# A change to a kernel

A Trainium2 kernel in raw Bass. Each change is traced through the code before it is run; then its result is given, and at the end why.

## The inputs

From the reference program:

~~~python
D_MODEL = 1024
BATCH = 1
SEQ = 256
DEPTH = 2
N_MIXERS = 3
Q_BLOCK = 128
ROPE_THETA = 500000.0
EPS = 1e-6
MAX_POS_OFFSET = 4096
SB_HEADS = 8
SB_HEAD_DIM = D_MODEL // SB_HEADS
MLA_HEADS = 8
MLA_Q_LORA = 256
MLA_KV_LORA = 128
MLA_NOPE_DIM = 128
MLA_ROPE_DIM = 64
MLA_V_DIM = D_MODEL // MLA_HEADS
DSA_HEADS = 8
DSA_KV_HEADS = 2
DSA_HEAD_DIM = 128
DSA_ROT_DIM = DSA_HEAD_DIM // 4
IDX_HEADS = 8
IDX_DIM = 64
IDX_ROT_DIM = IDX_DIM // 4
DSA_TOPK_MAX = 256
DSA_IN_WIDTH = (DSA_HEADS * DSA_HEAD_DIM + 2 * DSA_KV_HEADS * DSA_HEAD_DIM
                + IDX_HEADS * IDX_DIM + IDX_DIM + IDX_HEADS)
D_FF = 2816
N_EXPERTS = 8
TOP_K = 2
D_FF_EXPERT = 1408
kernel_name = 'hybrid_sb_mla_dsa_moe_adaln'
_drawn_inputs = setup_inputs
def setup_inputs(seed: int = 0) -> dict:
    key = jax.random.key(seed)
    keys = iter(jax.random.split(key, 40))
    def nrm(shape, scale):
        return jax.random.normal(next(keys), shape, jnp.float32) * scale
    def gain(shape):
        return 1.0 + nrm(shape, 0.02)
    d = D_MODEL
    n_a, n_b, n_c = _n_layers_of(N_MIXERS, 0), _n_layers_of(N_MIXERS, 1), _n_layers_of(N_MIXERS, 2)
    n_dense, n_moe = _n_layers_of(2, 0), _n_layers_of(2, 1)
    x = nrm((BATCH, SEQ, d), 1.0)
    c = nrm((BATCH, d), 1.0)
    offset = jax.random.randint(next(keys), (BATCH, 1), 0, MAX_POS_OFFSET, dtype=jnp.int32)
    positions = offset + jnp.arange(SEQ, dtype=jnp.int32)[None, :]
    return {
        'x': x,
        'c': c,
        'positions': positions,
        'ada_w': nrm((DEPTH, d, 6 * d), 0.5 * d ** -0.5),
        'ada_b': nrm((DEPTH, 6 * d), 0.02),
        'norm_g': gain((DEPTH, 4, d)),
        'sb_w_in': nrm((n_a, d, 3 * SB_HEADS * SB_HEAD_DIM), d ** -0.5),
        'sb_w_out': nrm((n_a, SB_HEADS * SB_HEAD_DIM, d), (SB_HEADS * SB_HEAD_DIM) ** -0.5),
        'mla_w_in': nrm((n_b, d, MLA_Q_LORA + MLA_KV_LORA + MLA_ROPE_DIM), d ** -0.5),
        'mla_g_q': gain((n_b, MLA_Q_LORA)),
        'mla_w_q_up': nrm((n_b, MLA_Q_LORA, MLA_HEADS * (MLA_NOPE_DIM + MLA_ROPE_DIM)), MLA_Q_LORA ** -0.5),
        'mla_g_kv': gain((n_b, MLA_KV_LORA)),
        'mla_w_kv_up': nrm((n_b, MLA_KV_LORA, MLA_HEADS * (MLA_NOPE_DIM + MLA_V_DIM)), MLA_KV_LORA ** -0.5),
        'mla_w_out': nrm((n_b, MLA_HEADS * MLA_V_DIM, d), (MLA_HEADS * MLA_V_DIM) ** -0.5),
        'dsa_w_in': nrm((n_c, d, DSA_IN_WIDTH), d ** -0.5),
        'dsa_g_kidx': gain((n_c, IDX_DIM)),
        'dsa_w_out': nrm((n_c, DSA_HEADS * DSA_HEAD_DIM, d), (DSA_HEADS * DSA_HEAD_DIM) ** -0.5),
        'ffn_w_gu': nrm((n_dense, d, 2 * D_FF), d ** -0.5),
        'ffn_w_down': nrm((n_dense, D_FF, d), D_FF ** -0.5),
        'moe_w_router': nrm((n_moe, d, N_EXPERTS), d ** -0.5),
        'moe_b_router': nrm((n_moe, N_EXPERTS), 0.01),
        'moe_w_gu': nrm((n_moe, N_EXPERTS, d, 2 * D_FF_EXPERT), d ** -0.5),
        'moe_w_down': nrm((n_moe, N_EXPERTS, D_FF_EXPERT, d), D_FF_EXPERT ** -0.5),
    }
def setup_inputs(seed=0):
    import zlib
    import numpy as np
    out = dict(_drawn_inputs(seed))
    spreads = {}
    factors = {'mla_g_q': 5.632, 'mla_g_kv': 3.383, 'moe_b_router': 3.139}
    for name, (base, spread) in spreads.items():
        noise = np.random.default_rng([zlib.crc32(name.encode()), seed]).standard_normal(out[name].shape)
        drawn = base * np.exp(spread * noise) if base else spread * noise
        out[name] = __import__('jax').numpy.asarray(drawn.astype(out[name].dtype))
    for name, factor in factors.items():
        out[name] = (out[name] * factor).astype(out[name].dtype)
    return out
~~~

## The kernel

This version passes the check below. Parts that the changes do not touch are left out, as marked.

~~~python
from contextlib import ExitStack
import concourse.bass as bass
from concourse import mybir
F32 = mybir.dt.float32
F32R = mybir.dt.float32r
I32 = mybir.dt.int32
ALU = mybir.AluOpType
ACT = mybir.ActivationFunctionType
AX = mybir.AxisListType
P = 128
T = 256
TC = T // P
D = 1024
DC = D // P
# ... lines 15 to 21 left out
HR = ROPE // 2
# ... lines 23 to 28 left out
EW = (4, 4, 3)
# ... lines 30 to 45 left out
NROWS = 21
def trunk(nc, x_d, c_d, pos_d, ada_w, ada_b, norm_g, sb_w_in, sb_w_out, mla_w_in, mla_g_q, mla_w_q_up,
# ... lines 48 to 94 left out
    no_of = {m: n for n, m in weight_no.items()}
# ... lines 96 to 109 left out
        at = (a * EFC + f0[g]) * 512
# ... lines 111 to 119 left out
    with ctx:
        cursor = [(nc.sbuf_base + 63) // 32 * 32]
        def sb(name, shape, dt=F32, at=None):
            if at is None:
                at = cursor[0]
                cursor[0] += (4 * piece_elems(shape[1:]) + 31) // 32 * 32
            return nc.alloc_sbuf_tensor_at(name, shape, dt, offset=at)
# ... lines 127 to 131 left out
        xhat = sb("xhat", [P, TC, D])
# ... lines 133 to 137 left out
        ident = sb("ident", [P, P])
# ... lines 139 to 141 left out
        before = sb("before", [P, P])
        turn_half = sb("turn_half", [P, P])
        cols = sb("cols", [P, DC, NROWS])
# ... lines 145 to 153 left out
        rstd = sb("rstd", [P, 8, TC])
# ... lines 155 to 162 left out
        trig = sb("trig", [P, 2, TC, 4, HR])
# ... lines 164 to 182 left out
        blank = sb("blank", [P, D])
# ... lines 184 to 194 left out
        base = cursor[0]
# ... lines 196 to 204 left out
        neg_ge_r = sb("neg_ge_r", [P, P], F32R, at=base + 36864)
        neg_one_r = sb("neg_one_r", [P, P], F32R, at=base + 37376)
        gT_hi = sb("gT_hi", [P, FC, T], F32R, at=base)
# ... lines 208 to 214 stand in the diff
        qra = sb("qra", [P, 4, T], at=base + 15360)
        qrT = sb("qrT", [P, 4, T], at=base + 19456)
        vm = sb("vm", [P, TC, D], at=base + 23552)
# ... lines 218 to 263 left out
        NB = 3
# ... lines 265 to 269 left out
        ps = ctx.enter_context(nc.psum_tensor("ps", [P, 8, 512], F32))
        def sem(name):
            return ctx.enter_context(nc.semaphore(name))
        landed = [sem(f"landed{r}") for r in range(R)]
        s_x, s_rows, s_small, s_out = sem("s_x"), sem("s_rows"), sem("s_small"), sem("s_out")
        freed = sem("freed")
        hi_done = sem("hi_done")
# ... lines 277 to 289 left out
        gate_mm, gate_ok, bias_in = sem("gate_mm"), sem("gate_ok"), sem("bias_in")
        s_gain = [sem(f"s_gain{w}") for w in range(2)]
# ... lines 292 to 298 stand in the diff
        ev_qkv, v_c0 = sem("ev_qkv"), sem("v_c0")
        z_mm, ln_ok, sp_ok, sphi, splo = sem("z_mm"), sem("ln_ok"), sem("sp_ok"), sem("sphi"), sem("splo")
# ... lines 301 to 305 left out
        trig_a, trig_ok = sem("trig_a"), sem("trig_ok")
        trig_mm, trigT_ok = sem("trig_mm"), sem("trigT_ok")
# ... lines 308 to 321 left out
        s_blank = sem("s_blank")
# ... lines 323 to 351 left out
        def paired_piece(n, third, q):
# ... lines 353 to 355 left out
            half = slice(512 * (q // 4), 512 * (q // 4) + 512)
# ... lines 357 to 367 left out
        def _(sp):
# ... lines 369 to 373 left out
            for n, (_, _, src, shape) in enumerate(stream):
                if n >= R:
                    sp.wait_ge(freed, n - R + 1)
# ... lines 377 to 384 left out
            for rows_d in (x_rows, y_rows):
                sp.dma_start(rows_d.rearrange("(p v) n -> p v n", p=P),
                             blank[:, :].unsqueeze(1).broadcast_to([P, VISITS + 1, D])).then_inc(s_blank, 16)
            def visit_experts(lo, hi):
                with sp.Fori(lo, hi) as i:
                    for k in range(NK):
                        sp.wait_ge(freed, N0 + k - R + 1 + NK * i)
                        src, shape = expert_piece(i - lo, k)
# ... lines 393 to 399 left out
        def _(pool):
            pool.memset(ones[:, :], 1.0).then_inc(consts, 1)
            pool.memset(neg_one[:, :], -1.0).then_inc(consts, 1)
            pool.memset(blank[:, :], 0.0).then_inc(consts, 1)
            pool.memset(turn_half[:, :], 0.0).then_inc(consts, 1)
            pool.memset(ident[:, :], 0.0).then_inc(consts, 1)
# ... lines 406 to 409 left out
            pool.affine_select(out=ident[:, :], in_=ident[:, :], compare_op=ALU.not_equal, fill=1.0, base=0,
# ... lines 411 to 424 left out
            def gate_bias(n):
                l, w = gates[n]
                seg = 3 * w + 2
                pool.wait_ge(freed, ada_no[(l, seg // 2, DC - 1)] + 1)
# ... lines 429 to 437 left out
            for n in range(2):
                half = slice(ROPE * (1 - n), ROPE * (2 - n))
# ... lines 440 to 443 left out
            pool.wait_ge(s_blank, 32)
            pool.wait_ge(xhat_done, TC * 4)
            pool.wait_ge(row_ok, 1)
            for r in range(2):
                for c in range(TC):
                    n = TC * r + c
                    pool.indirect_dma_start(x_rows, bass.IndirectOffsetOnAxis(ap=row_in[:, n:n + 1], axis=0),
                                            xhat[:, c, :], None).then_inc(s_rows_x, 16)
# ... lines 452 to 473 left out
        def _(act):
# ... lines 475 to 481 left out
            def hi(m):
# ... lines 483 to 493 left out
                act.activation(split_of(m)[0][:, 0:cols_n], ring[n % R][:, 0:cols_n], ACT.Copy).then_inc(hi_done, 1)
# ... lines 495 to 537 left out
            def late_squares(i, q, b0, m, out):
                act.wait_ge(base_ok, i + 1)
                for c in range(TC):
# ... lines 541 to 548 left out
                    act.activation(rstd[:, q, c:c + 1], ssq[:, q, c:c + 1], ACT.Sqrt, scale=1.0 / D,
# ... lines 550 to 561 left out
            def copy_later_rows():
                for b in range(2):
                    act.wait_ge(tr_done, 3 + b)
                    act.activation(t32[:, 4 + 2 * b:6 + 2 * b, :].rearrange("p k t -> p (k t)"), ps[:, 6 + b, :], ACT.Copy)\
                        .then_inc(x47_ok, 1)
            def modulated_hi(v, b0=0, first_half=True, second_half=True):
# ... lines 568 to 578 left out
                def upper(k0, k1):
                    act.activation(hT_hi[:, k0:k1, :], t32[:, k0:k1, :], ACT.Copy).then_inc(hThi, 1)
# ... lines 581 to 609 left out
            def head_hi(g):
                act.wait_ge(pv_mm, g + 1)
                act.activation(hT_hi[:, 4 * g:4 * g + 4, :].rearrange("p h t -> p (h t)"),
                               ps[:, 2 * g:2 * g + 2, :].rearrange("p b n -> p (b n)"), ACT.Copy).then_inc(oT_hi, 1)
# ... lines 614 to 616 left out
            act.activation(cond[:, :], cols[:, :, COND_ROW], ACT.Silu).then_inc(cond_ok, 1)
# ... lines 618 to 624 left out
            for c in range(TC):
                act.wait_ge(rstd_done, c + 1)
                act.activation(xhat[:, c, :], x[:, c, :], ACT.Copy, scale=rstd[:, 0, c:c + 1]).then_inc(xhat_done, 1)
# ... lines 628 to 646 left out
            def stick_upper(g):
                act.wait_ge(z_mm, 2)
                act.wait_ge(sp_ok, g + 1)
                act.activation(stick_hi[g][:, :, :], stick[g][:, :, :], ACT.Copy).then_inc(sphi, 1)
# ... lines 651 to 655 left out
            for g in range(4):
# ... lines 657 to 660 left out
                for b in range(2):
                    act.activation(qkT[:, h + 2 * b:h + 2 * b + 2, s * T:(s + 1) * T],
                                   ps[:, 2 * g + b, :].rearrange("p (a t) -> p a t", a=2), ACT.Copy,
                                   scale=(float(P) ** -0.5 if s == 0 else 1.0)).then_inc(ev_qkv, 1)
                if g == 2:
                    act.wait_ge(trig_a, 1)
                    for r in range(4):
                        ins = act.activation(trig[:, :, :, r, :], ang[:, :, :, :], ACT.Sin)
                    ins.then_inc(trig_ok, 1)
# ... lines 670 to 688 left out
            warm(ACT.Sqrt)
            early_squares(0, 1, 4, M + 3, junk)
            hi(M + 5)
# ... lines 692 to 697 stand in the diff
                act.activation(gT_hi[:, 2 * j:2 * j + 2, :], hid[j % 2][:, :, :], ACT.Copy).then_inc(gThi, 1)
            for j in range(FG):
                hi(M + 2 * j + 2)
# ... lines 701 to 712 left out
                hi(M + d)
            hi(M + FG)
            warm(ACT.Sqrt)
# ... lines 716 to 723 stand in the diff
            act.activation(cT_hi[:, 0:2, :], cT[:, 0:2, :], ACT.Copy).then_inc(cThi, 1)
            act.activation(sq[:, 0:2, :].rearrange("p k t -> p (k t)"), ps[:, 0, :], ACT.Square).then_inc(sq_ok, 1)
            act.wait_ge(used, M + 2)
            act.activation(sq[:, 2, :], ps[:, 1, 0:T], ACT.Square).then_inc(sq_ok, 1)
            act.activation(kra[:, :], ps[:, 1, T:2 * T], ACT.Copy).then_inc(kra_ok, 1)
            hi(M + 3)
            act.wait_ge(qr_up, 1)
            for b in range(2):
                ins = act.activation(qra[:, 2 * b:2 * b + 2, :].rearrange("p k t -> p (k t)"), ps[:, 2 + b, :], ACT.Copy)
# ... lines 733 to 738 left out
            act.activation(cT_hi[:, 2, :], cT[:, 2, :], ACT.Copy).then_inc(cThi, 1)
            def bank_of_q(b):
# ... lines 741 to 744 left out
                act.activation(qnT[:, 2 * b:2 * b + 2, :].rearrange("p k t -> p (k t)"), ps[:, 4 + b, :], ACT.Copy)\
# ... lines 746 to 749 left out
            for j in range(2):
                act.wait_ge(k_up_mm, j + 1)
                act.activation(knT[:, 2 * j:2 * j + 2, :].rearrange("p k t -> p (k t)"), ps[:, 1 - j, :], ACT.Copy)\
                    .then_inc(kT_a, 1)
            for c in range(TC):
                act.wait_ge(v_mm, 2 * c + 1)
                act.activation(vm[:, c, 0:512], ps[:, 4 + 2 * c, :], ACT.Copy).then_inc(v_a, 1)
# ... lines 757 to 768 left out
            def turned(u):
                act.wait_ge(pT_mm, u + 1)
                g, a = divmod(2 * u, 4)
                act.activation(prob[g][:, a:a + 2, :, :].rearrange("p h b n -> p h (b n)"),
                               ps[:, 2 * u:2 * u + 2, 0:3 * P], ACT.Copy).then_inc(pT_a, 1)
            def pair_hi(u):
                act.wait_ge(pv_mm, 2 + u + 1)
                act.activation(hT_hi[:, 2 * u:2 * u + 2, :], ps[:, 2 * u:2 * u + 2, 0:T], ACT.Copy).then_inc(oT_hi, 1)
# ... lines 777 to 787 left out
            def x_turned(c):
                act.wait_ge(xr_mm, 2 * c + 1)
                act.activation(xT32[:, c, 0:4, :].rearrange("p k n -> p (k n)"), ps[:, 2 * c, :], ACT.Copy)\
                    .then_inc(xr_a, 1)
            def ehi(i, k, uses=None):
                wait_expert_piece(act, i, k)
                act.wait_ge(used, M0 + max(k - NB + 1, 0) + NK * i if uses is None else uses)
                n_c = piece_elems(expert_piece(0, k % NK)[1])
                act.activation(m_hi[k % NB][:, 0:n_c], ring[(N0 + k) % R][:, 0:n_c], ACT.Copy).then_inc(hi_done, 1)
# ... lines 797 to 809 left out
            act.activation(rstd[:, 5, 1:2], ssq[:, 5, 1:2], ACT.Sqrt, scale=1.0 / D, bias=base_a[:, 1, 1:2]).then_inc(root_done, 1)
# ... lines 811 to 814 left out
            for c in range(TC):
                act.wait_ge(rstd_done, TC * 6 + c + 1)
                act.activation(xhat[:, c, :], x[:, c, :], ACT.Copy, scale=rstd[:, 6, c:c + 1]).then_inc(xhat_done, 1)
# ... lines 818 to 822 left out
            def x_first(b):
# ... lines 824 to 833 left out
                act.activation(xe_hi[:, 4 * b:4 * b + 4, :], xe32[:, 4 * b:4 * b + 4, :], ACT.Copy).then_inc(e_xhi, 1)
            def x_half(n, b):
# ... lines 836 to 842 left out
                act.activation(xe_hi[:, 4 * b:4 * b + 4, :], xe32[:, 4 * b:4 * b + 4, :], ACT.Copy).then_inc(e_xhi, 1)
            def y_out(n):
                act.wait_ge(used, n)
                act.activation(ysb[:, :].rearrange("p (a b) -> p a b", a=2), ps[:, 6:8, :], ACT.Copy).then_inc(e_y, 1)
# ... lines 847 to 853 left out
            def visit_hi(i, more):
# ... lines 855 to 859 left out
                def eg_hi(j):
                    act.wait_ge(e_hidT, EG * i + j + 1)
                    act.activation(eT_hi[:, f0[j]:f0[j] + EW[j], :].rearrange("p a b -> p (a b)"),
                                   ps[:, 2 * j, 0:gw[j]], ACT.Copy).then_inc(e_ghi, 1)
# ... lines 864 to 882 left out
            def term(c, r):
# ... lines 884 to 888 left out
                act.activation(dst, y_of[:, r, c, :], ACT.Copy, scale=wt[:, r, c:c + 1]).then_inc(macc_a, 1)
            def last_upper(a):
                act.activation(yl_hi[:, a * 512:(a + 1) * 512], ps[:, 6 + a, :], ACT.Copy).then_inc(ylhi, 1)
# ... lines 892 to 895 left out
            act.activation(eT_hi[:, f0[EG - 1]:EFC, :].rearrange("p a b -> p (a b)"),
                           ps[:, 2 * EG - 2, 0:gw[EG - 1]], ACT.Copy).then_inc(e_ghi, 1)
            act.wait_ge(sel_mm, 1)
            act.activation(selT[:, :], ps[:, 1, 0:T], ACT.Copy).then_inc(selT_ok, 1)
# ... lines 900 to 919 left out
            for c in range(TC):
# ... lines 921 to 925 left out
                act.activation(rstd[:, 7, c:c + 1], ssq[:, 7, c:c + 1], ACT.Sqrt, scale=1.0 / D, bias=base_a[:, 0, c:c + 1])\
                    .then_inc(root_done, 1)
            for c in range(TC):
                for h in range(2):
                    act.wait_ge(out_half, 2 * c + h + 1)
                    half = slice(512 * h, 512 * h + 512)
# ... lines 932 to 934 left out
        def _(dve):
            link = chain(dve, dve_step)
            pieces = [0]
            def lo(m):
                n = no_of[m]
                assert n == pieces[0], (n, pieces)
                pieces[0] += 1
                dve.wait_ge(hi_done, m + 1)
                cols_n = piece_elems(stream[n][3])
                dve.tensor_tensor(split_of(m)[1][:, 0:cols_n], ring[n % R][:, 0:cols_n],
                                  split_of(m)[0][:, 0:cols_n].bitcast(F32), ALU.subtract).then_inc(freed, 1)
            def ada(count):
                for _ in range(count):
# ... lines 948 to 956 left out
                    if k == 0:
                        dve.tensor_scalar(dst, ring[n % R][:, :], cond[:, 0:1], None, ALU.mult).then_inc(freed, 1)
                    else:
                        dve.wait_ge(freed, n)
                        dve.scalar_tensor_tensor(dst, ring[n % R][:, :], cond[:, k:k + 1], dst, ALU.mult,
                                                 ALU.add).then_inc(freed, 1)
            pairs = [0]
            def ada_pair():
# ... lines 965 to 970 left out
                for a in range(2):
# ... lines 972 to 974 left out
                    else:
                        if a == 0:
                            dve.wait_ge(freed, n)
# ... lines 978 to 980 left out
                    ins.then_inc(freed if a else ada_half, 1)
                    pairs[0] += 1 - a
            def inverse_root(u, c):
                dve.wait_ge(root_done, TC * u + c + 1)
                dve.reciprocal(rstd[:, u, c:c + 1], rstd[:, u, c:c + 1]).then_inc(rstd_done, 1)
            def rms(u, c):
                inverse_root(u, c)
                dve.wait_ge(rstd_done, TC * u + c + 1)
            def normalise(u, halves=range(TC)):
                for c in halves:
# ... lines 991 to 996 stand in the diff
                    if v == 0 and k >= 4:
                        dve.wait_ge(x47_ok, 2)
# ... lines 999 to 1003 left out
                def lower(n, k0, k1):
                    dve.wait_ge(hThi, h_before[v] + n + 1)
                    dve.tensor_tensor(hT_lo[:, k0:k1, :], t32[:, k0:k1, :], hT_hi[:, k0:k1, :].bitcast(F32),
# ... lines 1007 to 1022 left out
            def mod_shift(v, b, at=0):
                l, w = divmod(v, 2)
                dve.wait_ge(mod_mm, mod_no[v, 0])
                dve.tensor_tensor(shift[:, v, :], ps[:, b, at:at + DC], cols[:, :, bias_row(l, 3 * w)], ALU.add)\
                    .then_inc(mod_ok, 1)
            def mod_scale(v, b, at=0):
                l, w = divmod(v, 2)
                dve.wait_ge(mod_mm, mod_no[v, 1])
                link(dve.tensor_tensor(scale[:, v, :], ps[:, b, at + DC:at + 2 * DC], cols[:, :, bias_row(l, 3 * w + 1)],
                                       ALU.add))
                dve.scalar_tensor_tensor(scale[:, v, :], scale[:, v, :], 1.0, cols[:, :, 12 + 4 * l + 2 * w],
# ... lines 1034 to 1045 left out
            def down_residual():
                def gated_bank(c, h):
                    half = slice(512 * h, 512 * h + 512)
                    dve.tensor_tensor(xhat[:, c, half], ps[:, 4 + 2 * c + h, :], gate[1][:, half], ALU.mult)\
                        .then_inc(gated_d, 1)
                def join(c):
                    rms(3, c)
                    dve.wait_ge(gated_d, 2 * c + 2)
                    dve.scalar_tensor_tensor(x[:, c, :], xhat[:, c, :], rstd[:, 3, c:c + 1], x[:, c, :], ALU.mult,
# ... lines 1055 to 1067 left out
            def gated(i, q, c, h, b0, w):
# ... lines 1069 to 1072 left out
                half = slice(512 * h, 512 * h + 512)
                dve.tensor_tensor(xhat[:, c, half], ps[:, b0 + 2 * c + h, :], gate[w][:, half], ALU.mult).then_inc(gated_ok, 1)
            def settle(i, n, q, c):
                rms(q, c)
                dve.wait_ge(gated_ok, 4 * i + TC + c + 1)
                dve.scalar_tensor_tensor(x[:, c, :], xhat[:, c, :], rstd[:, q, c:c + 1], x[:, c, :], ALU.mult,
# ... lines 1079 to 1096 left out
            dve.tensor_copy(ident_r[:, :], ident[:, :])
# ... lines 1098 to 1102 left out
            dve.tensor_copy(cols[:, :, :], ps[:, 1, 0:DC * NROWS].rearrange("p (k r) -> p k r", k=DC)).then_inc(cols_ok, 1)
            dve.wait_ge(cond_ok, 1)
            def mod_half(a, sums):
                part = slice(4 * a, 4 * a + 4)
                dve.wait_ge(mod_mm, mod_no[0, 2 * a + 1])
                dve.tensor_tensor(shift[:, 0, part], sums[0], cols[:, part, bias_row(0, 0)], ALU.add).then_inc(mod_ok, 1)
                link(dve.tensor_tensor(scale[:, 0, part], sums[1], cols[:, part, bias_row(0, 1)], ALU.add))
                dve.scalar_tensor_tensor(scale[:, 0, part], scale[:, 0, part], 1.0, cols[:, part, 12], ALU.add, ALU.mult)\
# ... lines 1111 to 1120 left out
            dve.wait_ge(freed, 3)
            dve.scalar_tensor_tensor(dst, piece[:, 0], cond[:, 6:7], dst, ALU.mult, ALU.add).then_inc(acc_ok, 1)
            lo(0)
            mod_half(0, [ps[:, 3 * s, 0:4 * P:P] for s in range(2)])
            assert stream[pieces[0]][1] == (0, 0, 3)
            dve.memset(warm_out[:, 15:16], 0.0).then_inc(freed, 1)
# ... lines 1127 to 1129 left out
            lo(1)
            ada_pair()
            lo(2)
            ada_pair()
            ada_pair()
            lo(3)
# ... lines 1136 to 1138 left out
            lo(4)
# ... lines 1140 to 1175 left out
            for m in range(5, 10):
                lo(m)
# ... lines 1178 to 1186 left out
            lo(10)
# ... lines 1188 to 1192 left out
            lo(11)
            ada(1)
            M = first["sb_out"]
            lo(M)
# ... lines 1197 to 1200 left out
            lo(M + 1)
            ada(1)
            head_lo(1)
            lo(M + 2)
            lo(M + 3)
# ... lines 1206 to 1213 stand in the diff
            def g_lo(j):
                dve.wait_ge(gThi, j + 1)
                dve.tensor_tensor(gT_lo[:, 2 * j:2 * j + 2, :], hid[j % 2][:, :, :],
                                  gT_hi[:, 2 * j:2 * j + 2, :].bitcast(F32), ALU.subtract).then_inc(gTlo, 1)
            for j in range(FG):
                lo(M + 2 * j + 2)
# ... lines 1220 to 1222 left out
                lo(M + 2 * j + 3)
# ... lines 1224 to 1231 left out
            lo(M + 2)
            g_lo(FG - 1)
            ada(1)
            for d in range(3, FG):
                lo(M + d)
                if d < 8:
                    ada(1)
                if d == 4:
                    mod_shift(3, 2)
# ... lines 1241 to 1248 stand in the diff
            lo(M + 2)
            dve.wait_ge(lat_q, 1)
# ... lines 1251 to 1258 left out
            for n in range(2):
                half = slice(ROPE * n, ROPE * (n + 1))
                ins = dve.tensor_tensor(krT[half, n, :], kra[half, :], trigT[half, 0, :], ALU.mult)
            ins.then_inc(kr_ok, 1)
            lo(M + 3)
# ... lines 1264 to 1269 left out
            cos, sin = (trigT[:, n, :].unsqueeze(1).broadcast_to([P, 4, T]) for n in range(2))
            dve.wait_ge(kr_mm, 1)
            dve.wait_ge(cT_ok, 2)
            dve.tensor_tensor(kt[:, :], ps[:, 1, 0:T], trigT[:, 1, :], ALU.mult).then_inc(kr_read, 1)
            dve.wait_ge(cThi, 2)
            dve.tensor_tensor(cT_lo[:, 2, :], cT[:, 2, :], cT_hi[:, 2, :].bitcast(F32), ALU.subtract).then_inc(cTlo, 1)
            lo(M + 4)
# ... lines 1277 to 1283 left out
            for n in range(2):
                half = slice(ROPE * n, ROPE * (n + 1))
# ... lines 1286 to 1295 left out
            lo(M)
# ... lines 1297 to 1328 left out
            def pair_lo(u):
                dve.wait_ge(oT_hi, 2 + u + 1)
# ... lines 1331 to 1337 stand in the diff
            turned(0)
            row_scale(1)
            row_max(3)
            turned(1)
            row_scale(2)
# ... lines 1343 to 1348 stand in the diff
                                      ALU.mult).then_inc(mod_r, 1)
            lo(M + 2)
            lo(M + 3)
# ... lines 1352 to 1354 left out
            def gated_bank(c, h):
                half = slice(512 * h, 512 * h + 512)
                dve.tensor_tensor(xhat[:, c, half], ps[:, 2 * c + h, :], gate[0][:, half], ALU.mult).then_inc(gated_ok, 1)
# ... lines 1358 to 1361 left out
            rms(5, 0)
            dve.wait_ge(gated_ok, 6)
            dve.scalar_tensor_tensor(x[:, 0, :], xhat[:, 0, :], rstd[:, 5, 0:1], x[:, 0, :], ALU.mult, ALU.add).then_inc(x_done, 1)
# ... lines 1365 to 1368 left out
            rms(5, 1)
            dve.wait_ge(gated_ok, 8)
            dve.scalar_tensor_tensor(x[:, 1, :], xhat[:, 1, :], rstd[:, 5, 1:2], x[:, 1, :], ALU.mult, ALU.add).then_inc(x_done, 1)
# ... lines 1372 to 1374 left out
            def elo(i, k):
                dve.wait_ge(hi_done, M0 + k + 1 + NK * i)
                n_c = piece_elems(expert_piece(0, k % NK)[1])
                dve.tensor_tensor(m_lo[k % NB][:, 0:n_c], ring[(N0 + k) % R][:, 0:n_c],
                                  m_hi[k % NB][:, 0:n_c].bitcast(F32), ALU.subtract).then_inc(freed, 1)
            for c in range(TC):
                rms(6, c)
            dve.wait_ge(lg_mm, 1)
            dve.wait_ge(bias_ok, 1)
            for c in range(TC):
                ins = dve.scalar_tensor_tensor(lg[:, c, :], ps[:, 0, c * LW:c * LW + E], rstd[:, 6, c:c + 1], lg_add[:, :],
# ... lines 1386 to 1496 left out
            def joined(a, c):
                half = slice(512 * a, 512 * a + 512)
# ... lines 1499 to 1505 left out
            def gained(a, c):
                half = slice(512 * a, 512 * a + 512)
                dve.wait_ge(comb_ok, TC * a + c + 1)
                dve.tensor_tensor(xhat[:, c, half], macc[:, c, half], gate[1][:, half], ALU.mult).then_inc(gated_ok, 1)
# ... lines 1510 to 1528 left out
            for c in range(TC):
                rms(7, c)
                dve.wait_ge(gated_ok, 8 + TC + c + 1)
                for h in range(2):
                    half = slice(512 * h, 512 * h + 512)
                    dve.scalar_tensor_tensor(x[:, c, half], xhat[:, c, half], rstd[:, 7, c:c + 1], x[:, c, half], ALU.mult,
# ... lines 1535 to 1537 left out
        def _(pe):
            def three(out, a_hi, a_lo, b_hi, b_lo, start, stop):
                pe.matmul(out, a_hi, b_lo, start=start, stop=False)
                pe.matmul(out, a_hi, b_hi, start=False, stop=False)
# ... lines 1542 to 1548 stand in the diff
                for c in range(TC):
# ... lines 1550 to 1556 stand in the diff
                        if signal_bank is not None and (c, c0) != (TC - 1, groups[-1][0]):
                            ins.then_inc(signal_bank, 1)
                    if signal_c0 is not None and c == 0:
                        ins.then_inc(signal_c0, 1)
                ins.then_inc(used, 1)
            def half_product(m, g, c, k0, upper_first, done):
                bh, bl = (w[:, :].rearrange("p (k n) -> p k n", k=4) for w in split_of(m))
                o = ps[:, 2 * c + g, :]
                if upper_first:
                    pe.wait_ge(hi_done, m + 1)
                    for k in range(4):
                        pe.matmul(o, hT_hi[:, k0 + k, c * P:(c + 1) * P], bh[:, k, :], start=False, stop=False)
                        pe.matmul(o, hT_lo[:, k0 + k, c * P:(c + 1) * P], bh[:, k, :], start=False, stop=False)
                pe.wait_ge(freed, no_of[m] + 1)
                for k in range(4):
                    if upper_first:
                        ins = pe.matmul(o, hT_hi[:, k0 + k, c * P:(c + 1) * P], bl[:, k, :], start=False, stop=k == 3)
                    else:
                        ins = three(o, hT_hi[:, k0 + k, c * P:(c + 1) * P], hT_lo[:, k0 + k, c * P:(c + 1) * P], bh[:, k, :],
                                    bl[:, k, :], False, k == 3)
                if done is not None:
                    ins.then_inc(done, 1)
            def product_T(m, k0, b0, begin, end, v=None, half_way=None, by_k=False, behind_third=None):
                bh, bl = (w[:, :].rearrange("p (k n) -> p k n", k=4) for w in split_of(m))
                def at(f):
                    return ps[:, b0 + f // 2, (f % 2) * T:(f % 2 + 1) * T]
                def both_upper(f, k):
                    return pe.matmul(at(f), bh[:, k, f * P:(f + 1) * P], hT_hi[:, k0 + k, :],
                                     start=(begin and k == 0 and f % 2 == 0), stop=False, skip_group_check=True)
                def rows_lower(f, k, stop):
                    return pe.matmul(at(f), bh[:, k, f * P:(f + 1) * P], hT_lo[:, k0 + k, :], start=False, stop=stop,
                                     skip_group_check=True)
# ... lines 1589 to 1598 stand in the diff
                        pe.wait_ge(hThi, n)
                        for f in range(4):
                            both_upper(f, k)
                        if k == 0:
                            pe.wait_ge(freed, no_of[m] + 1)
# ... lines 1604 to 1606 left out
                        for f in range(4):
                            ins = rows_lower(f, k, end and k == 3 and f % 2 == 1)
                else:
# ... lines 1610 to 1622 stand in the diff
                            for k in range(4):
                                ins = weights_lower(f, k, False)
                        else:
                            for k in range(4):
                                both_upper(f, k)
                                rows_lower(f, k, False)
                                ins = weights_lower(f, k, end and k == 3 and f % 2 == 1)
                        if f == 1 and half_way is not None:
                            ins.then_inc(half_way, 1)
                ins.then_inc(used, 1)
            def keep_clock(n, b=7):
                for _ in range(n):
                    pe.matmul(ps[:, b, 0:P], ones[:, :], ones[:, :], start=True, stop=True)
            def transpose_xhat(v, b0=0, between=None):
# ... lines 1637 to 1644 stand in the diff
                                               xhat[:, c, k * P:(k + 1) * P], ident[:, :])
                        if c + 1 == TC:
                            ins.then_inc(tr_done, 1)
# ... lines 1648 to 1655 left out
            def gate_spread(n, b0, parts=range(2)):
                s = 3 * gates[n][1] + 2
                pe.wait_ge(bias_in, 16 * (n + 1))
                for a in parts:
                    ins = pe.matmul(ps[:, b0 + a, :], ones[:, :], acc[:, s * D + a * 512:s * D + (a + 1) * 512],
                                    start=True, stop=True)
                if a == 1:
                    ins.then_inc(gate_mm, 1)
            def ada_ready(l, thirds):
                pe.wait_ge(freed, ada_no[(l, thirds, DC - 1)] + 1)
# ... lines 1666 to 1670 left out
            for k in range(DC):
                ins = pe.transpose(ps[:, 1, k * NROWS:(k + 1) * NROWS], rows[0:NROWS, k * P:(k + 1) * P],
                                   ident[0:NROWS, 0:NROWS])
            ins.then_inc(rowsT, 1)
            pe.wait_ge(freed, 1)
            keep_clock(8, 2)
            transpose_xhat(0, 4)
            keep_clock(9, 2)
# ... lines 1679 to 1692 left out
            keep_clock(8, 2)
# ... lines 1694 to 1701 left out
            for m, (g, h) in enumerate(QKV_ORDER[0:8]):
# ... lines 1703 to 1706 left out
                if m == 1:
# ... lines 1708 to 1710 left out
                    pe.transpose(ps[:, 7, HR:HR + 3], lat_rows[0:3, :], ident[0:3, 0:3]).then_inc(freqT, 1)
# ... lines 1712 to 1726 left out
            def tails(g):
                pe.wait_ge(splo, g + 1)
                for part in (stick_hi[g], stick_lo[g]):
# ... lines 1730 to 1735 left out
                    ins = pe.matmul(ps[:, 3 * g + 2, :], neg_ge_r[:, :], part[:, 2, :], start=False,
                                    stop=part is stick_lo[g], skip_group_check=True)
# ... lines 1738 to 1780 left out
            gate_spread(0, 0)
            product(M + 3, 4, [(0, 512, bank(5, 2))], hT_hi, hT_lo, False, True, c0_done)
            pe.wait_ge(gate_ok, 1)
            pe.wait_ge(freed, ada_no[0, 2, 3] + 1)
            mod_columns(1, 0, (0,), width=P)
            keep_clock(2, 1)
# ... lines 1787 to 1797 stand in the diff
                    product_T(M + 2 * j + h, 4 * h, 2 * (j % 2), h == 0, h == 1, 1 if j == 0 else None)
            M = first["down"]
# ... lines 1800 to 1807 left out
                product(M + d, 2 * d, halves, gT_hi, gT_lo, d == 0, d == FG - 1, signal_bank=bank_done if d == FG - 1 else None)
            ada_ready(1, 2)
# ... lines 1810 to 1828 stand in the diff
            def latents_up(o, n, width, f, ks, begin):
                w_h, w_l = (w[n % 2][:, :].rearrange("p (k n) -> p k n", k=1) for w in (w_hi, w_lo))
                for k, row in enumerate(ks):
                    w = slice(k * width + f * P, k * width + (f + 1) * P)
                    pe.matmul(o, w_h[:, 0, w], cT_hi[:, row, :], start=begin and k == 0, stop=False, skip_group_check=True)
# ... lines 1834 to 1839 left out
            def q_up(u):
                pe.wait_ge(freed, no_of[M + 2 + u] + 1)
# ... lines 1842 to 1868 left out
            n = no_of[M + 4]
            pe.wait_ge(freed, n + 1)
# ... lines 1871 to 1882 left out
            for c in range(TC):
                for a in range(2):
                    w = slice(1024 + a * 512, 1024 + (a + 1) * 512)
# ... lines 1886 to 1900 left out
            def turn_prob(u):
                pe.wait_ge(prob_ok, u + 1)
                for h in (2 * u, 2 * u + 1):
                    for b in range(3):
                        ins = pe.transpose(ps[:, h, b * P:(b + 1) * P], prob[h // 4][:, h % 4, b, :], ident[:, :])
# ... lines 1906 to 1949 left out
            def turn_rows(c):
                pe.wait_ge(x_done, TC * 2 + c + 1)
                for b in range(2):
                    for a in range(4):
                        k = 4 * b + a
                        ins = pe.transpose(ps[:, 2 * c + b, a * P:(a + 1) * P], x[:, c, k * P:(k + 1) * P], ident[:, :])
# ... lines 1956 to 1963 left out
            keep_clock(3, 5)
# ... lines 1965 to 1974 left out
            keep_clock(3, 5)
            gate_spread(3, 4)
# ... lines 1977 to 1986 left out
            keep_clock(5, 7)
            pe.wait_ge(xhat_done, TC * 4)
            def picked(c, k):
                return pe.matmul(ps[:, (1, 2, 3, 7)[k // 2], (k % 2) * P:(k % 2 + 1) * P], xhat[:, c, k * P:(k + 1) * P],
# ... lines 1991 to 2017 left out
            def visit(i, more):
                def gate_up(k):
                    pe.wait_ge(hi_done, M0 + k + 1 + NK * i)
                    j, q = divmod(k, 4)
                    bh, bl = (m[k % NB][:, 0:4 * gw[j]].rearrange("p (k s n) -> p k s n", k=2, s=2)
# ... lines 2023 to 2035 left out
                    pe.wait_ge(freed, N0 + k + 1 + NK * i)
# ... lines 2037 to 2041 left out
                def down(a, g):
                    k = NG + EG * a + g
                    pe.wait_ge(hi_done, M0 + k + 1 + NK * i)
                    bh, bl = (m[k % NB][:, 0:EW[g] * 512].rearrange("p (k n) -> p k n", k=EW[g]) for m in (m_hi, m_lo))
# ... lines 2046 to 2050 left out
                    pe.wait_ge(freed, N0 + k + 1 + NK * i)
# ... lines 2052 to 2087 left out
            def placed(a):
                pe.wait_ge(selT_ok, 1)
                for y, ready in ((yl_hi, ylhi), (yl_lo, yllo)):
                    pe.wait_ge(ready, a + 1)
# ... lines 2092 to 2154 left out
~~~

## The check

Each version is built for the chip and then run in the instruction-level simulator with its race detector on. The run must end, and the outputs must be finite and agree with the reference within bounds. A version can fail by a data race, a semaphore race, a deadlock, NaN or inf, wrong values, a read of memory that it has not written, or a refusal by the build. The simulator fills memory that was never written with NaN and refuses most reads of bytes that still belong to an earlier tile. The race detector takes semaphore waits and drains, with what follows from them, as order. Queue order serves between TensorE's matmuls and transposes, except in the row-tile case below; on another engine it does not order a compute instruction's write after an earlier compute instruction's read, whatever the distance. It also counts as data races, when nothing orders them, two engines on one PSUM bank and 32-partition quadrant, reads included; two matmuls from different row tiles of one tiling mode into one bank and quadrant; and two Pool instructions in which different Q7 cores both read or both write the same 16 partitions, the cores being counted from each operand's start partition. A wait on an engine's compute instruction covers its earlier compute instructions. Most reads of SBUF or PSUM bytes last written under another tensor's name are refused, padding included.

## Change 1, to the kernel above

~~~diff
--- before.py
+++ after.py
@@ -208,7 +208,7 @@
         gT_lo = sb("gT_lo", [P, FC, T], F32R, at=base + 22528)
         hid = [sb(f"hid{b}", [P, 2, T], at=xhat_at + 2048 * b) for b in range(2)]
         sq = sb("sq", [P, 3, T], at=base)
-        trigT = sb("trigT", [P, 2, T], at=base + 4096)
+        trigT = blank[:, 0:2 * T].rearrange("p (s t) -> p s t", s=2)
         cT = sb("cT", [P, 3, T], at=base + 6144)
         cT_hi = sb("cT_hi", [P, 3, T], F32R, at=base + 9216)
         cT_lo = sb("cT_lo", [P, 3, T], F32R, at=base + 12288)
@@ -292,7 +292,7 @@
         ss_done, root_done, eps_ok = sem("ss_done"), sem("root_done"), sem("eps_ok")
         rstd_done = sem("rstd_done")
         x_done = sem("x_done")
-        xhat_done = sem("xhat_done")
+        xhat_done, xhat_half = sem("xhat_done"), sem("xhat_half")
         tr_done = sem("tr_done")
         t_done, t_act, hThi, hTlo = sem("t_done"), sem("t_act"), sem("hThi"), sem("hTlo")
         kr_read, qr_read, e_x01, macc_a = sem("kr_read"), sem("qr_read"), sem("e_x01"), sem("macc_a")
@@ -692,6 +692,9 @@
             late_squares(0, 1, 4, M + 3, junk)
             new_squares(2, 0, junk)
             modulated_hi(1, 4)
+            act.wait_ge(trig_mm, 1)
+            act.wait_ge(s_blank, 32)
+            act.activation(blank[:, 0:2 * T], ps[:, 3, :], ACT.Copy).then_inc(trigT_ok, 1)
             M = first["gu"]
             def g_hi(j):
                 act.wait_ge(hid_ok, j + 1)
@@ -716,8 +719,6 @@
             hi(M + FG + 1)
             down_squares(M + FG - 1)
             M = first["mla_in"]
-            act.wait_ge(trig_mm, 1)
-            act.activation(trigT[:, :, :].rearrange("p s t -> p (s t)"), ps[:, 1, :], ACT.Copy).then_inc(trigT_ok, 1)
             modulated_hi(2, 4)
             hi(M + 2)
             act.wait_ge(cT_ok, 1)
@@ -991,6 +992,11 @@
                     rms(u, c)
                     dve.tensor_scalar(xhat[:, c, :], x[:, c, :], rstd[:, u, c:c + 1], None, ALU.mult)\
                         .then_inc(xhat_done, 1)
+            def normalise_by_columns(u, c):
+                rms(u, c)
+                for cols, ready in ((slice(0, 512), xhat_half), (slice(512, D), xhat_done)):
+                    dve.tensor_scalar(xhat[:, c, cols], x[:, c, cols], rstd[:, u, c:c + 1], None, ALU.mult)\
+                        .then_inc(ready, 1)
             def modulated(v, b0=0, first_half=True, second_half=True):
                 def modulate(k):
                     dve.wait_ge(tr_done, 4 * v + k // 2 + 1)
@@ -1206,8 +1212,9 @@
             lo(M + 4)
             gate_rows(0, 0)
             gated_residual(0, 0, 1, 4, 0)
-            normalise(2)
+            normalise(2, (0,))
             mod_cols(1, 0)
+            normalise_by_columns(2, 1)
             modulated(1, 4)
             lo(M + 5)
             M = first["gu"]
@@ -1241,8 +1248,9 @@
             M = first["mla_in"]
             lo(M)
             down_residual()
-            normalise(4)
+            normalise(4, (0,))
             mod_cols(2, 0)
+            normalise_by_columns(4, 1)
             modulated(2, 4)
             lo(M + 1)
             gate_rows(2, 2)
@@ -1331,7 +1339,6 @@
                 dve.tensor_tensor(hT_lo[:, 2 * u:2 * u + 2, :], ps[:, 2 * u:2 * u + 2, 0:T],
                                   hT_hi[:, 2 * u:2 * u + 2, :].bitcast(F32), ALU.subtract).then_inc(oT_lo, 1)
             row_max(0)
-            lo(M + 1)
             row_max(1)
             row_scale(0)
             row_max(2)
@@ -1343,6 +1350,8 @@
             row_scale(3)
             for u in range(4):
                 pair_lo(u)
+                if u == 2:
+                    lo(M + 1)
                 if u == 0:
                     mod_scale(3, 1, 480)
                     dve.tensor_tensor(wr_mod[:, :, :], wr[:, :, :], scale[:, 3, :].unsqueeze(2).broadcast_to([P, DC, E]),
@@ -1542,7 +1551,7 @@
                 return pe.matmul(out, a_lo, b_hi, start=False, stop=stop)
             def product(m, k0, groups, a_hi, a_lo, begin, end, signal_c0=None, second_half=None, signal_bank=None):
                 n = no_of[m]
-                pe.wait_ge(freed, n + 1)
+                pe.wait_ge(hi_done, m + 1)
                 shape = stream[n][3]
                 kc, width = shape[0], piece_elems(shape[1:])
                 bh, bl = (w[:, 0:kc * width].rearrange("p (k n) -> p k n", k=kc) for w in split_of(m))
@@ -1550,7 +1559,17 @@
                     if c == 1 and second_half is not None:
                         pe.wait_ge(*second_half)
                     for c0, cn, out in groups:
-                        for k in range(kc):
+                        first_group = c == 0 and c0 == groups[0][0]
+                        for k in range(kc if first_group else 0):
+                            a = slice(c * P, (c + 1) * P)
+                            pe.matmul(out(c), a_hi[:, k0 + k, a], bh[:, k, c0:c0 + cn], start=begin and k == 0, stop=False)
+                            pe.matmul(out(c), a_lo[:, k0 + k, a], bh[:, k, c0:c0 + cn], start=False, stop=False)
+                        if first_group:
+                            pe.wait_ge(freed, n + 1)
+                            for k in range(kc):
+                                ins = pe.matmul(out(c), a_hi[:, k0 + k, c * P:(c + 1) * P], bl[:, k, c0:c0 + cn],
+                                                start=False, stop=end and k == kc - 1)
+                        for k in range(0 if first_group else kc):
                             ins = three(out(c), a_hi[:, k0 + k, c * P:(c + 1) * P], a_lo[:, k0 + k, c * P:(c + 1) * P],
                                         bh[:, k, c0:c0 + cn], bl[:, k, c0:c0 + cn],
                                         begin and k == 0, end and k == kc - 1)
@@ -1589,10 +1608,7 @@
                 def weights_lower(f, k, stop):
                     return pe.matmul(at(f), bl[:, k, f * P:(f + 1) * P], hT_hi[:, k0 + k, :], start=False, stop=stop,
                                      skip_group_check=True)
-                if v is not None:
-                    pe.wait_ge(hi_done, m + 1)
-                else:
-                    pe.wait_ge(freed, no_of[m] + 1)
+                pe.wait_ge(hi_done, m + 1)
                 if v is not None and (k0 == 0 or by_k):
                     for k in range(4):
                         n = h_before[v] + (k + 1 if k0 == 0 else 5 + k if v == 0 else 5 + k // 2)
@@ -1610,13 +1626,13 @@
                     for f in range(4):
                         if f == 3 and behind_third is not None:
                             behind_third()
-                        if v is not None and f == 0:
+                        if f == 0:
                             for k in range(4):
-                                if k % 2 == 0:
+                                if v is not None and k % 2 == 0:
                                     pe.wait_ge(hThi, h_before[v] + 5 + k // 2)
                                 both_upper(f, k)
                             for k in range(4):
-                                if k % 2 == 0:
+                                if v is not None and k % 2 == 0:
                                     pe.wait_ge(hTlo, h_before[v] + 5 + k // 2)
                                 rows_lower(f, k, False)
                             pe.wait_ge(freed, no_of[m] + 1)
@@ -1637,8 +1653,13 @@
                 for c in range(TC):
                     if c and between is not None:
                         keep_clock(*between)
-                    pe.wait_ge(xhat_done, TC * v + c + 1)
+                    if v and c:
+                        pe.wait_ge(xhat_half, v)
+                    else:
+                        pe.wait_ge(xhat_done, TC * v + c + 1)
                     for b in range(4):
+                        if v and c and b == 2:
+                            pe.wait_ge(xhat_done, TC * v + c + 1)
                         for a in range(2):
                             k = 2 * b + a
                             ins = pe.transpose(ps[:, b0 + b, a * T + c * P:a * T + (c + 1) * P],
@@ -1787,11 +1808,19 @@
             mod_columns(1, 0, (1,), width=P)
             keep_clock(1, 1)
             transpose_xhat(1, 4, (1, 1))
-            keep_clock(5, 1)
+            pe.wait_ge(trig_ok, 1)
+            for n in range(2):
+                for c in range(TC):
+                    ins = pe.matmul(ps[:, 3, (TC * n + c) * P:(TC * n + c + 1) * P],
+                                    trig[:, n, c, :, :].rearrange("p r f -> p (r f)"), ident[:, :],
+                                    start=True, stop=True)
+            ins.then_inc(trig_mm, 1)
             M = first["gu"]
             for j in range(FG):
                 if j >= 2:
                     pe.wait_ge(hid_ok, j - 1)
+                if j == 1:
+                    pe.wait_ge(trigT_ok, 1)
                 if j == 5:
                     gate_spread(1, 4)
                 for h in range(2):
@@ -1810,19 +1839,11 @@
             pe.wait_ge(hid_ok, FG)
             pe.wait_ge(mod_ok, mod_no[3, 0])
             mod_columns(2, 0, (0,), width=P)
-            gate_spread(2, 2)
-            pe.wait_ge(trig_ok, 1)
-            for n in range(2):
-                for c in range(TC):
-                    ins = pe.matmul(ps[:, 1, (TC * n + c) * P:(TC * n + c + 1) * P],
-                                    trig[:, n, c, :, :].rearrange("p r f -> p (r f)"), ident[:, :],
-                                    start=True, stop=True)
-            ins.then_inc(trig_mm, 1)
+            gate_spread(2, 2, (0,))
             mod_columns(2, 0, (1,), width=P)
             transpose_xhat(2, 4)
+            gate_spread(2, 2, (1,))
             pe.wait_ge(mod_ok, mod_no[2, 1])
-            keep_clock(4, 0)
-            pe.wait_ge(trigT_ok, 1)
             M = first["mla_in"]
             for h in range(2):
                 product_T(M + h, 4 * h, 0, h == 0, h == 1, v=2, half_way=lat_q if h == 1 else None)
~~~

### Trace

**Step 1. The hunks in order.**
- `trigT`: its own tensor at base+4096 becomes a view of `blank[:, 0:512]`, shaped [P, 2, 256].
- Semaphores: `xhat_half` is added.
- ScalarE: the `trigT` copy moves from before `modulated_hi(2, 4)` to after `modulated_hi(1, 4)`. It reads bank 3 instead of bank 1 and gains `act.wait_ge(s_blank, 32)`. The old copy is removed.
- VectorE: `normalise_by_columns` is added. It is used for (2, 1) and (4, 1), with `mod_cols` between the two row halves. `lo(M + 1)` of the mla output weights moves after `pair_lo(2)`.
- TensorE `product`: waits `hi_done` first, and waits `freed` after the upper-weight products of the first group.
- TensorE `product_T`: always waits `hi_done`. The f == 0 branch now also serves v None.
- `transpose_xhat`: for v nonzero and c = 1, waits `xhat_half` >= v, then `xhat_done` before b == 2.
- TensorE main line: the trig matmuls move to bank 3 before the gu loop. j == 1 waits `trigT_ok`. `gate_spread(2, 2)` is split in two, and some `keep_clock` calls go.

**Step 2. The `blank` view.** `blank` is [P, 1024] fp32, so columns 0:512 exist and the rearrange gives [P, 2, 256]. The Pool memset writes `blank`. Two SP DMAs read it, each with `.then_inc(s_blank, 16)`. Overwriting it needs both reads finished, and 32 is their full count. The Trainium skill's DMA page states that only the full increment of 16 per DMA means that all the data landed. So `act.wait_ge(s_blank, 32)` is the right fence against a race. The tensor name stays `blank`, so a name mismatch does not arise for later VectorE reads such as `trigT[half, 0, :]`.

**Step 3. When does `s_blank` reach 32?** The SP body prints `for n, (_, _, src, shape) in enumerate(stream):` with `if n >= R: sp.wait_ge(freed, n - R + 1)`. After it, at the same indentation as that `for`, comes `for rows_d in (x_rows, y_rows): sp.dma_start(...).then_inc(s_blank, 16)`. The blank DMAs are therefore issued only after SP has gone through the whole stream. The last trip, n = len(stream) - 1, needs `freed` >= len(stream) - R.

In the version before, the printed waiter on `s_blank` is `pool.wait_ge(s_blank, 32)`, beside `xhat_done` >= `TC * 4` and `row_ok`, close to the expert rows. That point comes long after the stream. The new waiter on ScalarE stands before the gu loop of layer 0.

**Step 4. What does the stream hold after this point?** VectorE's `lo(m)` takes `n = no_of[m]`, asserts `n == pieces[0]`, and reads `stream[n][3]`. Every piece passed to `lo` is thus in `stream`, in that order. The expert pieces are numbered separately from `N0` on and are loaded in `visit_experts`.

At ScalarE's new wait the last `hi` visible is `hi(M + 5)` with M the sb_out index. VectorE's matching calls are `lo(M + 4)` and `lo(M + 5)`, the latter directly before `M = first["gu"]`. The next gu call on both engines is `hi(M + 2 * j + 2)` and `lo(M + 2 * j + 2)`, so pieces gu 0 and gu 1 are already split.

FG follows from 2816 / 256 = 11, since each j fills two 128-row chunks of `gT_hi`. The pieces still to be split after gu 1 are:
- gu: 2 * 11 - 2 = 20
- down: 11, one per d
- mla_in group: M to M+4, at least 5
- mla output group: M to M+3, at least 4

That is at least 40, without the modulation pieces that `ada(1)` consumes in between.

**Step 5. Can a deep ring hide this?** A piece is up to 4 x 512 fp32 elements, which `product_T` views as `k=4` of width 512. That is 8 KiB per partition in a ring slot. The Trainium skill's SBUF page gives 224 KiB active per partition, so R could not exceed 28 even if the ring used everything. R is on a line left out, but the bound is enough: the last stream load needs all but R pieces freed, and at least 40 are outstanding where at most 28 may be.

**Step 6. Can `freed` advance while ScalarE waits?** `lo(gu + 2)` begins with `dve.wait_ge(hi_done, m + 1)`. That increment comes from `hi(gu + 2)` on ScalarE, which stands in `for j in range(FG)` after the new wait. ScalarE issues its stream in order, so `hi(gu + 2)` is not reached. `pieces` forces VectorE to take pieces in stream order, so no later piece is freed first. Any `ada` pieces ahead of gu 2 add only their own counts, and the 40 still lie behind.

The cycle is: ScalarE waits for `s_blank` 32; SP must first finish the stream; SP waits for `freed`; VectorE waits for `hi_done`; ScalarE must first pass its wait. Could hidden lines 377 to 384 issue the DMAs earlier? The printed increment site for `s_blank` is the loop after the stream, and its indentation puts it outside the load loop. Two increments of 16 from it are exactly what Pool's 32 expects.

**Step 7. Bank 3 and the trig matmuls.** The four matmuls write disjoint 128-column parts of bank 3, each with `start=True`. A clear removes bits, not data, and nothing accumulates. gu j = 0 uses banks 0 and 1. j = 1 uses banks 2 and 3 and waits for `trigT_ok`. That wait would guard the ScalarE read of bank 3; in this version it is one more waiter behind the cycle.

**Step 8. `xhat_half`.** v = 1 corresponds to `normalise_by_columns(2, 1)` (count 1), and v = 2 to (4, 1) (count 2). Transposes b = 0 and 1 read k 0 to 3, which are columns 0:512. b = 2 waits for `xhat_done` at 2v + 2, and the second half increments it once, so its count is unchanged. The local name `cols` in the helper shadows the tensor only inside that function, which does not use the tensor.

**Step 9. `product` and `product_T`.** The upper products need only `hi_done`, and the `bl` reads come after `freed` >= n + 1 on the same TensorE queue. In `product` the first group still starts with `begin and k == 0` and stops on the last `bl` matmul. With v None the hThi and hTlo waits are skipped; the caller's own operand waits are partly left out, so this stays open. The moved `lo(M + 1)` still precedes `lo(M + 2)`: u == 2 falls inside the pair loop, before it. Its consumer is partly left out too.

**Step 10. Weighing.** The race fence on `blank` is correct in value but stands too early in ScalarE's order. The cycle does not depend on timing: SP cannot reach the blank DMAs until some dozen or more pieces have been split that ScalarE must itself split after the wait. No output can be finished before it, and the open operand waits of step 9 could at most add another fault. The forecast is a deadlock, met in layer 0 just before the gu loop.

Verdict before the run: it deadlocks (chance of passing: 4 in 100).

### Result

The version deadlocked.

~~~text
DeadlockException: Deadlock detected!
simulate(): machine quiescent with 11 timeline(s) still parked — deadlock:
  Core 0: DVE waits for ACT, ACT waits for SP, SP waits for DVE.
  The program has branches, so an instruction said to be still to come may never run.
  Core 0: DVE is stuck at I-2017 (TensorTensor, kernel.py:945): hi_done (Sem111) is 18 and must be >= 19. ACT I-1068 (Activation, kernel.py:494) would add 1, but comes 2 instructions after I-1065, where ACT is stuck; 75 more instructions would add to it.
  Core 0: ACT is stuck at I-1065 (Activation, kernel.py:697): s_blank (Sem232) is 0 and must be >= 32. SP I-409 (DMACopy, kernel.py:386) would add 16, but comes 66 instructions after I-281, where SP is stuck; 1 more instruction would add to it.
  Core 0: SP is stuck at I-281 (DMACopy, kernel.py:351): freed (Sem110) is 38 and must be >= 39. DVE I-2017 (TensorTensor, kernel.py:945) would add 1, but DVE is stuck at it; 103 more instructions would add to it.
  Core 0: PL is stuck at I-759 (DMACopy, kernel.py:429): freed (Sem110) is 38 
~~~

## Trying a fix

Steps 3 and 6 found it. DVE waits for `hi_done` 19 (18 reached), ACT for `s_blank` 32 (0 reached), SP for `freed` 39 (38 reached). The message is cut in PL's line. The two `blank` DMAs must be issued before SP needs `freed` 39.

~~~diff
--- before.py
+++ after.py
@@ -375,4 +375,8 @@
                 if n >= R:
                     sp.wait_ge(freed, n - R + 1)
+                if n == R + 8:
+                    for rows_d in (x_rows, y_rows):
+                        sp.dma_start(rows_d.rearrange("(p v) n -> p v n", p=P),
+                                     blank[:, :].unsqueeze(1).broadcast_to([P, VISITS + 1, D])).then_inc(s_blank, 16)
                 for g in gains_at.get(weight_no.get(n), ()):
                     l, w = gates[g]
@@ -383,7 +387,4 @@
                 load(sp, n, src, shape)
             sp.wait_ge(consts, 7)
-            for rows_d in (x_rows, y_rows):
-                sp.dma_start(rows_d.rearrange("(p v) n -> p v n", p=P),
-                             blank[:, :].unsqueeze(1).broadcast_to([P, VISITS + 1, D])).then_inc(s_blank, 16)
             def visit_experts(lo, hi):
                 with sp.Fori(lo, hi) as i:
~~~

SP now issues both DMAs after `freed` 9, well below the 38 reached, so `s_blank` gets its 32 without ACT. By then DVE has copied `ident`, which Pool fills after the memset of `blank`, so the read of `blank` is very likely ordered. No memory is added. The main risk is a race hidden so far: `product` and `product_T` now start on `hi_done`, and left-out operand or bank waits may have leaned on `freed`. Chance of passing: 66 in 100.

The patched version passed the check.

The check passed, so the cycle is gone and no race appeared on `blank`; the patched version was not run on a chip. It cures the fault, giving up the zeroing's place behind the stream's loads. The forecast's "without ACT" is too broad: `freed` 9 includes `lo` pieces that need earlier `hi` calls. `product_T` with `v` given already began on `hi_done`. The patch also puts both DMAs ahead of `sp.wait_ge(consts, 7)`, which stood before them. That `ident` orders the memset leaned on left-out waits.

## Why change 1 failed

The deciding rule comes from the code: a wait must not stand, on its own engine, ahead of work that the awaited increment needs. Before the change `trigT` was a tensor of its own at `base + 4096`, apart from `blank`, and the only printed waiter on `s_blank` was Pool's late `pool.wait_ge(s_blank, 32)`.

A chip would hang too: the same semaphores form the cycle, and the queues of ScalarE and VectorE are strict FIFO by the skill pages. Not run there.

The trace in hindsight. The forecast was right. Steps 3 to 6 decided it, and they hold: the place of the blank DMAs in SP's order, then the order of `hi(gu + 2)` behind the new wait. Recount: 20 + 11 + 5 + 4 = 40 pieces outstanding against a ring of at most 224 / 8 = 28 slots, and `hi_done` at 18 agrees with gu 0 and gu 1 having been split. Step 6's doubt about lines left out closes, since no blank DMA had been issued. Step 9 rested on partly omitted lines for operand waits and for the consumer of the moved `lo(M + 1)`; the patched version leaves those lines alone and passed the check.

To carry over. When a change reuses a buffer and adds a wait for its earlier readers, find where those readers are issued, and check that nothing ahead of them on that queue needs work the waiting engine does after the wait.
